# A change to a kernel

A Trainium2 kernel in raw Bass. Each change is traced through the code before it is run; then its result is given, and at the end why.

## The inputs

From the reference program:

~~~python
D_MODEL = 1024
BATCH = 1
SEQ = 512
DEPTH = 2
DEC_BATCH = 8
DEC_SEQ = 4
PAST_LEN = 4096
PAGE_SIZE = 128
N_HEADS = 4
HEAD_K = 128
HEAD_V = 128
MIX_K = N_HEADS * HEAD_K
MIX_V = N_HEADS * HEAD_V
CONV_W = 4
CONV_DIM = 2 * MIX_K + MIX_V
CHUNK = 64
N_BRANCH = 3
D_FF = -(-8 * D_MODEL // (3 * 256)) * 256
ROPE_BASE = 10000.0
EPS = 1e-6
F_TINY = 1e-30
_SPLITS = (('gdn_q', MIX_K), ('gdn_k', MIX_K), ('gdn_v', MIX_V), ('gdn_z', MIX_V),
           ('gdn_a', N_HEADS), ('gdn_b', N_HEADS),
           ('ret_q', MIX_K), ('ret_k', MIX_K), ('ret_v', MIX_V), ('ret_g', MIX_V),
           ('hg_q', MIX_K), ('hg_f', MIX_K), ('hg_i', MIX_V), ('hg_g', MIX_V),
           ('merge', N_BRANCH * D_MODEL))
N_IN = sum(s for _, s in _SPLITS)
kernel_name = 'hybrid_gdn_retnet_hgrn2_gated_merge_step'
_drawn_inputs = setup_inputs
def setup_inputs(seed: int = 0) -> dict:
    key = jax.random.key(seed)
    ks = jax.random.split(key, 32)
    f32 = jnp.float32
    def nrm(k, shape, s):
        return jax.random.normal(k, shape, f32) * s
    return {
        'x_prompt': nrm(ks[0], (BATCH, SEQ, D_MODEL), 1.0),
        'x_sample': nrm(ks[1], (DEC_BATCH, DEC_SEQ, D_MODEL), 1.0),
        'state_gdn': nrm(ks[2], (DEPTH, DEC_BATCH, N_HEADS, HEAD_K, HEAD_V), 0.1),
        'state_gdn_conv': nrm(ks[3], (DEPTH, DEC_BATCH, CONV_W - 1, CONV_DIM), 1.0),
        'state_ret': nrm(ks[4], (DEPTH, DEC_BATCH, N_HEADS, HEAD_K, HEAD_V), 0.1),
        'state_hgrn': nrm(ks[5], (DEPTH, DEC_BATCH, N_HEADS, HEAD_K, HEAD_V), 0.1),
        'c_prompt': nrm(ks[6], (BATCH, D_MODEL), 1.0),
        'c_sample': nrm(ks[7], (DEC_BATCH, D_MODEL), 1.0),
        'w_in': nrm(ks[8], (DEPTH, D_MODEL, N_IN), D_MODEL ** -0.5),
        'conv_w': nrm(ks[9], (DEPTH, CONV_W, CONV_DIM), CONV_W ** -0.5),
        'gdn_a_log': jnp.log(jax.random.uniform(ks[10], (DEPTH, N_HEADS), f32, 1.0, 16.0)),
        'gdn_dt_bias': nrm(ks[11], (DEPTH, N_HEADS), 0.1),
        'gdn_norm': 1.0 + nrm(ks[12], (DEPTH, HEAD_V), 0.02),
        'hgrn_lb': nrm(ks[13], (DEPTH, MIX_K), 0.5),
        'hgrn_norm': 1.0 + nrm(ks[14], (DEPTH, HEAD_V), 0.02),
        'w_branch': nrm(ks[15], (DEPTH, N_BRANCH, MIX_V, D_MODEL), MIX_V ** -0.5),
        'w_out': nrm(ks[16], (DEPTH, D_MODEL, D_MODEL), D_MODEL ** -0.5),
        'w_ada': nrm(ks[17], (DEPTH, D_MODEL, 6 * D_MODEL), 0.5 * D_MODEL ** -0.5),
        'b_ada': nrm(ks[18], (DEPTH, 6 * D_MODEL), 0.01),
        'norm_mix': 1.0 + nrm(ks[19], (DEPTH, D_MODEL), 0.02),
        'norm_ffn': 1.0 + nrm(ks[20], (DEPTH, D_MODEL), 0.02),
        'w_gate_up': nrm(ks[21], (DEPTH, D_MODEL, 2 * D_FF), D_MODEL ** -0.5),
        'w_down': nrm(ks[22], (DEPTH, D_FF, D_MODEL), D_FF ** -0.5),
        'final_norm': 1.0 + nrm(ks[23], (D_MODEL,), 0.02),
    }
def setup_inputs(seed=0):
    import zlib
    import numpy as np
    out = dict(_drawn_inputs(seed))
    spreads = {}
    factors = {'gdn_dt_bias': 4.085,
     'gdn_norm': 30.067,
     'hgrn_norm': 25.355,
     'norm_ffn': 7.09,
     'final_norm': 8.391}
    for name, (base, spread) in spreads.items():
        noise = np.random.default_rng([zlib.crc32(name.encode()), seed]).standard_normal(out[name].shape)
        drawn = base * np.exp(spread * noise) if base else spread * noise
        out[name] = __import__('jax').numpy.asarray(drawn.astype(out[name].dtype))
    for name, factor in factors.items():
        out[name] = (out[name] * factor).astype(out[name].dtype)
    return out
~~~

## The kernel

This version passes the check below. Parts that the changes do not touch are left out, as marked.

~~~python
from contextlib import ExitStack
import numpy as np
import concourse.bass as bass
from concourse import mybir
F32 = mybir.dt.float32
F32R = mybir.dt.float32r
U32 = mybir.dt.uint32
ALU = mybir.AluOpType
ACT = mybir.ActivationFunctionType
P = 128
D = 1024
DEPTH = 2
SEQ = 512
NS, LS = 8, 4
H = 4
DFF = 2816
CONV_W = 4
# ... lines 18 to 20 left out
KD = D // P
HALF, PH, SH = 272, 256, 16
T = 2 * HALF
NCH = SEQ // P
SW = NS * LS
SLOTS, SLOT_KT = 4, 4
# ... lines 27 to 29 left out
NCQ = 12
NJ = 1 + NS
# ... lines 32 to 34 left out
P_CONV = 0
P_NMIX = P_CONV + NCQ * CONV_W
P_NFFN = P_NMIX + KD
P_BADA = P_NFFN + KD
P_GNORM = P_BADA + 6 * KD
P_HNORM = P_GNORM + 1
P_ALOG = P_HNORM + 1
P_DT = P_ALOG + 1
P_W = P_DT + 1
# ... lines 44 to 48 left out
C_DRET = C_SIN + T
C_IRET = C_DRET + H * P
C_DRETS = C_IRET + H * P
# ... lines 52 to 61 left out
C_JOIN = C_SPR + 2 * P
C_ONE = C_JOIN + 16
C_W = C_ONE + P
C_RESET = C_W
C_ALL = C_RESET + T
def constants():
# ... lines 68 to 84 left out
    scale = P ** -0.5
    for h in range(H):
        decay = np.where(s <= t, np.exp(lg[h] * (t - s)), 0.0) * scale
        c[:, C_DRET + h * P:C_DRET + (h + 1) * P] = decay
        own = slice(h * SW, (h + 1) * SW)
# ... lines 90 to 114 left out
class Counts:
    def __init__(self, eng, own):
        self.eng, self.own, self.n = eng, own, {}
    def next(self, sem, n=1):
        self.n[sem] = self.n.get(sem, 0) + n
        self.eng.wait_ge(sem, self.n[sem])
    def peek(self, sem, ahead=1):
        self.eng.wait_ge(sem, self.n.get(sem, 0) + ahead)
    def skip(self, sem, n=1):
        self.n[sem] = self.n.get(sem, 0) + n
    def link(self, ins):
        self.n[self.own] = self.n.get(self.own, 0) + 1
        ins.then_inc(self.own, 1)
    def settle(self):
        self.eng.wait_ge(self.own, self.n[self.own])
def stream():
    tiles, slabs = [], []
    def add(name, i, source, kt):
        mine = []
        for first in range(0, kt, SLOT_KT):
# ... lines 135 to 138 left out
    def block(name, table, first, count):
# ... lines 140 to 167 left out
TILES, SLABS = stream()
BASE = {}
for at, (name, _, _) in enumerate(TILES):
# ... lines 171 to 179 left out
class Feed:
    def __init__(self, first):
        self.tile, self.step = first, 0
    def take(self, n, limit):
        while n and self.tile < limit:
            at = self.tile, self.step
# ... lines 186 to 196 left out
def last_slab(tile):
    return TILES[tile][2][-1][0]
def trunk(nc, consts_in, x_in, c_in, params_in, fnorm_in, lb_in, conv_in, w_first, w_ret, w_hg, w_merge, w_out,
          w_gu, w_dn, w_ada_first, w_ada, s_gdn, s_ret, s_hg, y_out, gdn_p, conv_out, ret_p, hg_p, gdn_s, ret_s, hg_s):
    ctx = ExitStack()
    def sb(name, shape, dt=F32):
        return ctx.enter_context(nc.sbuf_tensor(name, shape, dt))
    sems = {}
    def sig(name):
        if name not in sems:
            sems[name] = ctx.enter_context(nc.semaphore(name))
        return sems[name]
    X = sb("x", [P, KD, T])
    HH = sb("h_hi_lo", [P, 2, KD, T], F32R)
    raw = sb("w_raw", [P, SLOTS, SLOT_KT * P])
    whl = sb("w_hi_lo", [P, SLOTS, 2, SLOT_KT * P], F32R)
    C = sb("consts", [P, C_W])
    PRS = sb("params", [P, DEPTH, P_W])
    MOD = sb("mod", [P, 6 * KD, NJ])
# ... lines 216 to 218 left out
    ST = sb("state", [P, H, P])
# ... lines 220 to 222 left out
    SCG = sb("scale_gain", [P, KD, NJ])
# ... lines 224 to 227 left out
    with ExitStack() as plain:
        BR = plain.enter_context(nc.sbuf_tensor("tiles", [P, 32 * T], F32))
        R = plain.enter_context(nc.sbuf_tensor("scratch", [P, 16 * T], F32))
    with ExitStack() as split:
        AH = split.enter_context(nc.sbuf_tensor("ffn_hi_lo", [P, 2, KF, T], F32R))
        split.enter_context(nc.sbuf_tensor("between", [P, 18 * T], F32))
        OH = split.enter_context(nc.sbuf_tensor("o_hi_lo", [P, 2, H, T], F32R))
    GP = ctx.enter_context(nc.psum_tensor("gemm_psum", [P, 4, 512], F32))
    B = ctx.enter_context(nc.psum_tensor("mix_psum", [P, 4, 512], F32))
# ... lines 237 to 264 left out
    ones = C[:, C_ONE:C_W]
    join = C[:, C_JOIN:C_JOIN + NJ]
# ... lines 267 to 289 left out
    GQ, GK, GV, GZ = 0, 4, 8, 12
    RQ, RK, RV, RG = 16, 20, 24, 28
    KK, HQ, HF, HV, HG = 0, 4, 8, 12, 16
# ... lines 293 to 296 left out
        t.update(eg=t["u"], dt=t["t"], w=t["a"], uv=t["t"])
# ... lines 298 to 331 left out
    ADR = BR[:, 26 * T:26 * T + 2 * D]
    ADA_SLOTS = 7
    ADA_EARLY = 4
    ada_slot = [BR[:, 12 * T + i * D:12 * T + (i + 1) * D] for i in range(ADA_SLOTS)]
    ada_part = [R[:, 6640 + i * 512:7152 + i * 512] for i in range(2)]
    ADA_STEPS = (3, 5, 6)
# ... lines 338 to 344 stand in the diff
            return [({"first": w_first, "ret": w_ret, "hg": w_hg, "out": w_out}[name][l, i][:, a:b], 0)]
        m = int(name[-1])
        if name.startswith("gate"):
            if first == 0:
                return [(w_merge[l, m, i, 0][:, a:b], 0)]
            return [(w_merge[l, m, i, 0][:, a:6 * P], 0), (w_merge[l, m, i, 1][:, 0:2 * P], 6 * P - a)]
        if name.startswith("branch"):
            return [(w_merge[l, m, i, 1][:, 2 * P:6 * P], 0)]
# ... lines 353 to 359 stand in the diff
    buf_free = [sig("gemm_buffer_0_free"), sig("gemm_buffer_1_free")]
    full = [sig(f"bank_{i}_full") for i in range(4)]
    free = [sig(f"bank_{i}_free") for i in range(4)]
    own = {e: sig(f"{e}_steps") for e in ("vector", "scalar", "gpsimd", "tensor")}
    def gp(tile, p0=0, p1=P):
        return GP[p0:p1, tile % 2 * 2:tile % 2 * 2 + 2, 0:HALF]
    def bank4(b, n=H):
        return B[:, b, 0:n * P].rearrange("p (h t) -> p h t", h=n)
# ... lines 368 to 373 left out
    def packed(first):
        return flat(first).rearrange("p (h t) -> p h t", h=1)
# ... lines 376 to 379 left out
    def conditioned(pe, bank, at, w):
        for kk in range(KD):
            p0 = 32 * (kk % 4)
# ... lines 383 to 392 stand in the diff
            sp.dma_start(SCG[:, :, :], c_in[:, :, :]).then_inc(sig("c_landed"), 16)
# ... lines 394 to 406 stand in the diff
            act.activation(CS[:, :, 0:NJ], SCG[:, :, :], ACT.Silu).then_inc(sig("c_gated"), 1)
            act.wait_ge(sig("lb_shifted"), 1)
            act.activation(LB[:, :, :], LB[:, :, :], ACT.Exp).then_inc(sig("lb_exp"), 1)
            act.wait_ge(sig("x_landed"), 16)
            for i in range(KD):
                if i >= 2:
                    act.wait_ge(sig("first_summed"), i - 1)
                act.activation(sq_x[i % 2], X[:, i, :], ACT.Square).then_inc(sig("first_square"), 1)
            act.wait_ge(sig("first_summed"), KD)
            act.wait_ge(sig("constants_set"), 1)
            act.activation(halves(RSTD), B[:, 0:2, 0:HALF], ACT.Sqrt, scale=1.0 / D, bias=epsc).then_inc(sig("first_root"), 1)
            for i in range(4):
                act.wait_ge(sig("first_group_done"), i + 1)
                act.activation(ADR[:, i * 4 * P:(i + 1) * 4 * P], B[:, 2 + i % 2, :], ACT.Copy).then_inc(sig("first_copied"), 1)
        @block.tensor
        def _(pe):
            pe.wait_ge(sig("ones_landed"), 16)
            for i in range(KD):
                pe.wait_ge(sig("first_square"), i + 1)
                for h in range(2):
                    mm = pe.matmul(B[:, h, 0:HALF], ones, sq_x[i % 2][:, h * HALF:(h + 1) * HALF],
                                   start=i == 0, stop=i == KD - 1)
                mm.then_inc(sig("first_summed"), 1)
            pe.wait_ge(sig("c_gated"), 1)
            pe.wait_ge(sig("c_padded"), 1)
            for i in range(4):
                pe.wait_ge(sig(f"first_group_landed_{i}"), 16)
                if i >= 2:
# ... lines 435 to 445 stand in the diff
            k.link(dve.memset(epsc, EPS))
            k.link(dve.memset(onec, 1.0))
            k.settle()
            dve.nop().then_inc(sig("constants_set"), 1)
            dve.wait_ge(sig("lb_landed"), 16)
            top, tot = MISC[:, 8:8 + H], MISC[:, 12:12 + H]
            k.settle()
            k.link(dve.tensor_copy(top, LB[:, 0, :]))
            for l in range(1, DEPTH):
                k.settle()
                k.link(dve.tensor_tensor(top, top, LB[:, l, :], ALU.max))
            k.settle()
            dve.tensor_tensor(LB[:, :, :], LB[:, :, :], top.unsqueeze(1).broadcast_to([P, DEPTH, H]),
                              ALU.subtract).then_inc(sig("lb_shifted"), 1)
            dve.wait_ge(sig("lb_exp"), 1)
            k.link(dve.tensor_copy(tot, LB[:, 0, :]))
            for l in range(1, DEPTH):
                k.settle()
                k.link(dve.tensor_tensor(tot, tot, LB[:, l, :], ALU.add))
            k.settle()
            k.link(dve.reciprocal(tot, tot))
            k.settle()
            k.link(dve.tensor_tensor(LB[:, :, :], LB[:, :, :], tot.unsqueeze(1).broadcast_to([P, DEPTH, H]), ALU.mult))
            k.settle()
            k.link(dve.tensor_copy(top, LB[:, 0, :]))
            for l in range(1, DEPTH):
                k.settle()
                k.link(dve.tensor_tensor(LB[:, l, :], LB[:, l, :], LB[:, l - 1, :], ALU.add))
            k.settle()
            k.link(dve.tensor_tensor(LB[:, :, :], LB[:, :, :], top.unsqueeze(1).broadcast_to([P, DEPTH, H]),
                                     ALU.subtract))
# ... lines 477 to 492 stand in the diff
            def _(sp):
                k = Counts(sp, None)
# ... lines 495 to 509 stand in the diff
                def drain(limit):
                    fill(10 ** 6, limit)
                def load_states(n):
                    if n == 0:
                        sp.wait_ge(sig("stored_x"), 16)
                        sp.wait_ge(sig("h_ready"), KD)
                    else:
                        sp.wait_ge(sig("stored_sample"), 16 * H * n)
                    for h in range(H):
                        sp.dma_start(S8[:, h], (s_gdn, s_ret, s_hg)[n][l, :, h].rearrange("b k v -> k b v")
                                     ).then_inc(sig("states_landed"), 16)
                def store_prompt(n):
                    k.next(sig("prompt_state_done"))
                    sp.dma_start((gdn_p, ret_p, hg_p)[n][l].rearrange("h k v -> k h v"), ST[:, :, :]
                                 ).then_inc(sig("stored_prompt"), 16)
                def store_states(n):
                    for h in range(H):
                        k.next(sig("sample_state_done"))
                        sp.dma_start((gdn_s, ret_s, hg_s)[n][l, :, h].rearrange("b k v -> k b v"), S8[:, h]
                                     ).then_inc(sig("stored_sample"), 16)
                def load_ada(j):
                    s = j % ADA_SLOTS
# ... lines 532 to 538 stand in the diff
                ada = ADA_SLOTS
                for n in range(CONV_END):
                    load_slabs(last_slab(n) + SLOTS + 2)
                    if n == 0:
                        sp.wait_ge(sig("h_ready"), KD)
                        for j in range(ADA_EARLY, ADA_SLOTS):
                            load_ada(j)
                    for _ in ADA_STEPS if n else ():
# ... lines 547 to 552 left out
                sp.wait_ge(sig("conv_saved"), 1)
                sp.dma_start(conv_out[l], CONV1[:, :, :]).then_inc(sig("stored_conv"), 16)
                drain(RG_END)
# ... lines 556 to 558 left out
                drain(M0_END)
                store_prompt(1)
                drain(HG_END)
                store_states(1)
                load_states(2)
                drain(M1_END)
                store_prompt(2)
                drain(G2_END)
                store_states(2)
                fill(4 * H, BASE["out"])
                sp.wait_ge(sig("stored_sample"), 16 * H * 3)
                sp.dma_start(X[:, :, :], y_out[:, :, :]).then_inc(sig("x_back"), 16)
                fill(4 * H + KD, BASE["silu0"])
                if ahead:
# ... lines 573 to 592 stand in the diff
                def acquire(b):
                    k.next(free[b])
# ... lines 595 to 600 stand in the diff
                    if step == 0 and tile >= 2:
                        pe.wait_ge(buf_free[tile % 2], tile // 2)
                    if fresh:
                        k.next(fresh)
                    last = step == len(TILES[tile][2]) - 1
                    for p, (a, b) in enumerate(((0, 0), (0, 1), (1, 0))):
                        for h in range(2):
                            mm = pe.matmul(GP[:, 2 * (tile % 2) + h, 0:HALF], whl[:, n % SLOTS, a, j * P:(j + 1) * P],
                                           rhs[:, b, step, h * HALF:(h + 1) * HALF],
                                           start=step == 0 and p == 0, stop=last and p == 2)
                    if j == kt - 1:
                        mm.then_inc(slab_done, 1)
# ... lines 613 to 616 left out
                def drain(limit, fresh=None, count=0):
                    first = feed.tile
                    for tile, step in feed.take(10 ** 6, limit):
                        k_tile(tile, step, fresh if tile == first and step < count else None)
                def hcol(bank, h, w=P):
                    return B[:, bank, h * w:(h + 1) * w]
                def per_head(bank, product, done=None, n=H):
                    acquire(bank)
                    for h in range(n):
                        mm = product(h)
# ... lines 627 to 633 left out
                def x_sums():
# ... lines 635 to 640 left out
                    for h in range(2):
                        mm = pe.matmul(B[:, h, 0:HALF], ones, sq_x[1][:, h * HALF:(h + 1) * HALF], start=False, stop=True)
# ... lines 643 to 648 left out
                def four_sums(sq, j, first, last):
# ... lines 650 to 653 left out
                    for h in range(2):
                        for i in range(H):
                            mm = pe.matmul(B[32 * i:32 * i + 32, h, 0:HALF], hot[:, j, :], sq[i][:, h * HALF:(h + 1) * HALF],
# ... lines 657 to 665 left out
                def out_and_state(b0, qg, sc, kend, val):
                    acquire(b0)
                    for h in range(H):
                        pe.matmul(hcol(b0, h), ST[:, h, :], qg[h], start=True, stop=False)
                        mm = pe.matmul(hcol(b0, h), val[h], sc[:, h, :], start=False, stop=True)
                    mm.then_inc(full[b0], 1)
                    per_head(b0 + 1, lambda h: pe.matmul(hcol(b0 + 1, h), kend[h], val[h], start=True, stop=True))
                def read_states(bank, queries):
                    for half in range(2):
                        acquire(bank + half)
                        for h in range(H):
                            mm = pe.matmul(B[32 * h:32 * h + 32, bank + half, :], queries[:, h * SW:(h + 1) * SW],
                                           S8[:, h, 4 * half:4 * half + 4, :], start=True, stop=True, skip_group_check=True)
                        mm.then_inc(full[bank + half], 1)
                def pick(out, read, fresh):
                    o4 = out.rearrange("p (h b t) -> p h b t", h=H, b=NS)
                    for b in range(NS):
                        mm = pe.matmul(o4[:, :, b, :], read[:, b, :], pick_seq[:, :, b, :], start=fresh,
# ... lines 684 to 745 left out
                def ada_tile():
# ... lines 747 to 755 left out
                    mm = conditioned(pe, 3, slice(p0, p0 + P), w)
                    mm.then_inc(sig("ada_used"), 1)
                def ada_join(g):
# ... lines 759 to 761 left out
                    for j in range(g * ADA_LOT, min((g + 1) * ADA_LOT, 4 * KD)):
                        o = j % ADA_LOT * P
                        mm = pe.matmul(B[:, 2, j * NJ:(j + 1) * NJ], ada_part[g % 2][:, o:o + P], join, start=True, stop=True)
# ... lines 765 to 767 left out
                        k_tile(tile, step, sig("h_ready") if n == 0 else None)
# ... lines 769 to 836 left out
                def gdn_finish(c, limit):
# ... lines 838 to 848 left out
                    for h in range(H):
                        pe.matmul(hcol(b0 + 1, h), t["u"][:, h, :], t["v"][:, h, :], start=True, stop=False)
                        mm = pe.matmul(hcol(b0 + 1, h), t["w"][:, h, :], ST[:, h, :], start=False, stop=True)
# ... lines 852 to 927 left out
                def hg_level(lv, half):
                    m = 1 << lv
                    k.next(sig(f"hg_factors_{half}"))
                    bank = hg_bank(lv, half)
                    acquire(bank)
                    for j in range(2):
                        at = cols(2 * half + j)
                        for h in range(H):
                            o = (j * H + h) * 64
                            mm = pe.matmul(B[:, bank, o:o + 64].rearrange("p (n t) -> p n t", t=m), brt[:, KK + h, at],
# ... lines 938 to 945 left out
                def hg():
# ... lines 947 to 953 left out
                        turn(c, tiles_of(c, HV, 8), sig("values_turned"))
# ... lines 955 to 962 left out
                            turn(c, tiles_of(c, KK, 4), sig("keys_turned"))
                    fill(4, M1_END)
                    per_head(0, lambda h: pe.matmul(hcol(0, 0), flat(4), flat(0), start=True, stop=True), n=1)
                    turn(1, tiles_of(NCH, HV, 8), sig("values_turned"))
# ... lines 967 to 977 left out
                            turn(1, tiles_of(NCH, KK, 4), sig("keys_turned"))
# ... lines 979 to 982 left out
                    drain(M1_END)
                gdn()
                out_norm(0, RG_END)
                drain(RG_END)
                pe.wait_ge(sig("o_ready"), 2)
                ret()
                out_norm(1, HG_END)
                drain(HG_END)
                pe.wait_ge(sig("o_ready"), 4)
                hg()
                out_norm(2, G2_END)
                drain(G2_END)
                pe.wait_ge(sig("o_ready"), 6)
                drain(BASE["out"])
                drain(BASE["silu0"], sig("h_ready"), KD)
                if ahead:
                    for i in range(2):
                        ada_group_sum(i)
                x_sums()
                if ahead:
                    for i in range(2, 4):
# ... lines 1004 to 1010 stand in the diff
                drain(len(TILES), sig("act_ready"), KF)
                x_sums()
            @block.vector
            def _(dve):
                k = Counts(dve, own["vector"])
                def release(*banks):
                    k.settle()
                    for b in banks:
                        dve.nop().then_inc(free[b], 1)
                def say(name):
                    k.settle()
                    dve.nop().then_inc(sig(name), 1)
# ... lines 1023 to 1029 stand in the diff
                    k.next(sig("root_ready"))
                    release(0, 1)
                    k.link(dve.reciprocal(RSTD, RSTD))
# ... lines 1033 to 1043 stand in the diff
                    def samples(op, in0, m):
                        k.link(dve.tensor_tensor(YS.rearrange("p i (b t) -> p i b t", t=LS), in0,
                                                 bc(m[:, :, 1:].unsqueeze(3), [P, KD, NS, LS]), op))
                        k.settle()
                    scaled(0)
                    k.link(dve.tensor_tensor(split_samples(YS), columns(X), bc(sample(RSTD).unsqueeze(1), [P, KD, 2, SH]),
                                             ALU.mult))
                    k.settle()
                    by_b = YS.rearrange("p i (b t) -> p i b t", t=LS)
                    samples(ALU.mult, by_b, SCG[:, :, :])
                    samples(ALU.add, by_b, MOD[:, shift:shift + KD, :])
                    dve.nop().then_inc(sig("samples_ready"), 1)
                    scaled(1)
                    k.next(sig("samples_hi"))
                    k.link(dve.tensor_tensor(columns(HH[:, 1]), split_samples(YS), columns(HH[:, 0]).bitcast(F32), ALU.subtract))
                    k.settle()
                    for i in range(KD):
                        k.next(sig("h_hi"))
                        dve.scalar_tensor_tensor(out=prompt(HH[:, 1, i, :]), in0=prompt(YP[i % 2]),
                                                 scalar=MOD[:, shift + i, 0:1], in1=prompt(HH[:, 0, i, :]).bitcast(F32),
                                                 op0=ALU.add, op1=ALU.subtract).then_inc(sig("h_ready"), 1)
                        if i + 2 < KD:
                            dve.wait_ge(sig("h_ready"), h_base[0] + i + 1)
                            scaled(i + 2)
                    h_base[0] += KD
# ... lines 1069 to 1074 stand in the diff
                    k.link(dve.tensor_tensor(SCT[:, :].rearrange("p (a b t) -> p a b t", a=2, b=4),
                                             by_seq(src[:, :, PH:HALF]), bc(g4.unsqueeze(3), [P, 2, 4, LS]), ALU.mult))
                    k.settle()
                    k.link(dve.tensor_tensor(sample(xi), sample(xi), SCT[:, :].rearrange("p (a b) -> p a b", a=2), ALU.add))
                    k.link(dve.scalar_tensor_tensor(
                        out=prompt(xi), in0=src[:, :, 0:PH], scalar=MOD[:, gate + i, 0:1],
                        in1=prompt(xi), op0=ALU.mult, op1=ALU.add))
                    k.settle()
# ... lines 1083 to 1090 stand in the diff
                    dve.tensor_tensor(sq_sum, a, sq_x[i % 2], ALU.add).then_inc(sig("x_summed"), 1)
                    dve.wait_ge(sig("x_summed"), sum_base[0] + i)
                    if i == KD - 2:
                        sum_base[0] += KD - 2
                        k.skip(sig("x_square"))
                sum_base = [0]
                def rope(tile):
# ... lines 1098 to 1101 left out
                    dve.tensor_tensor(halves(out), gp(tile), halves(C[:, C_COS:C_SIN]), ALU.mult
                                      ).then_inc(buf_free[tile % 2], 1)
                    k.link(dve.tensor_tensor(tmp, tmp, C[:, C_SIN:C_DRET], ALU.mult))
                    k.settle()
                    dve.tensor_tensor(out, out, tmp, ALU.add).then_inc(sig("rope_slot_free"), 1)
# ... lines 1107 to 1141 left out
                def drain(limit):
                    fill(10 ** 6, limit)
                for b in range(4):
                    dve.nop().then_inc(free[b], 1)
                dve.nop().then_inc(sig("rope_slot_free"), 2)
                dve.nop().then_inc(sig("merge_slot_free"), 2)
                def modulation(first, count):
                    k.link(dve.tensor_tensor(
# ... lines 1150 to 1159 stand in the diff
                k.next(sig("a_exp"))
                k.link(dve.tensor_scalar(neg_a, neg_a, -1.0, None, ALU.mult))
                for i in range(2):
                    k.link(dve.memset(XP[i][:, 0:3], 0.0))
# ... lines 1164 to 1167 left out
                dve.tensor_copy(halves(ABROW), gp(0, 0, 64)).then_inc(buf_free[0], 1)
# ... lines 1169 to 1173 left out
                def gate_args():
                    dve.wait_ge(buf_free[0], 1)
# ... lines 1176 to 1249 left out
                for first in (GK, GQ):
                    for half in range(2):
                        src, x = four_banks(), half_of(first, half)
# ... lines 1253 to 1279 left out
                def sample_outputs(n, limit):
# ... lines 1281 to 1294 left out
                    first = (GQ, RQ, HQ)[n]
# ... lines 1296 to 1303 left out
                def sample_states(n, half):
# ... lines 1305 to 1307 left out
                    for h in range(H):
                        k.next(full[h])
                        if n == 1:
                            at = S8[:, h, 4 * half:4 * half + 4, :].rearrange("p b v -> p (b v)")
# ... lines 1312 to 1322 left out
                def out_norm(n, limit):
                    o, z = ((GQ, GZ), (RQ, RG), (HQ, HG))[n]
                    k.settle()
                    if n == 1:
                        say("outputs_ready")
                        for i in range(H):
                            src, b = bank_pair(i)
# ... lines 1330 to 1341 left out
                    gain = {0: PR[:, P_GNORM:P_GNORM + 1], 1: 1.0, 2: PR[:, P_HNORM:P_HNORM + 1]}[n]
                    if n == 0:
                        dve.wait_ge(sig("stored_conv"), 16)
                    for half in range(2):
                        src, zi = four_banks(), half_of(z, half)
# ... lines 1347 to 1357 left out
                def low_part(z, half):
                    k.next(sig("o_hi"))
                    at = slice(half * HALF, (half + 1) * HALF)
# ... lines 1361 to 1488 left out
                def ret_scores(c):
                    nh, t, b0 = ret_parts(c)
                    at = C_DRETS if c == NCH else C_DRET
# ... lines 1492 to 1538 left out
                def hg():
# ... lines 1540 to 1556 left out
                    for lv in range(LEVELS):
                        for half in range(2):
                            bank = hg_bank(lv, half)
# ... lines 1560 to 1567 left out
                    dve.tensor_tensor(sq, sq, sf, ALU.mult).then_inc(sig("hg_sample_factors"), 1)
# ... lines 1569 to 1581 left out
                drain(RG_END)
                k.settle()
                dve.wait_ge(sig("stored_prompt"), 16)
                ret()
                out_norm(1, HG_END)
                drain(HG_END)
                k.settle()
                dve.wait_ge(sig("stored_prompt"), 32)
                hg()
                out_norm(2, G2_END)
                drain(G2_END)
                def low_merged(i):
                    k.next(sig("m_hi"))
                    dve.tensor_tensor(HH[:, 1, i, :], MG[:, i, :], HH[:, 0, i, :].bitcast(F32), ALU.subtract
                                      ).then_inc(sig("h_ready"), 1)
                for i in range(KD):
                    branch(BASE["branch2"] + i, 2)
                    say("merged")
                    if i:
                        low_merged(i - 1)
                low_merged(KD - 1)
                h_base[0] += KD
# ... lines 1604 to 1620 stand in the diff
                        wait_tile(tile)
                        k.link(dve.tensor_tensor(halves(FT[:, 1, :]), gp(tile), halves(FT[:, 0, :]), ALU.mult))
                        k.settle()
                        dve.nop().then_inc(buf_free[tile % 2], 1)
                        dve.nop().then_inc(sig("ffn_slot_free"), 1)
                        k.link(dve.tensor_copy(AH[:, 0, i, :], FT[:, 1, :]))
                        k.settle()
                        k.link(dve.tensor_tensor(AH[:, 1, i, :], FT[:, 1, :], AH[:, 0, i, :].bitcast(F32), ALU.subtract))
                        say("act_ready")
                    for i in range(KD):
                        add_gated(BASE[f"down{f}"] + i, 5 * KD, f == 1)
                norm()
            @block.scalar
            def _(act):
                k = Counts(act, own["scalar"])
# ... lines 1636 to 1642 stand in the diff
                def early_table():
                    f(MISC[:, 5:6], epsc, ACT.Sqrt)
                def root(rows, scale, sums):
                    early_table()
                    k.next(sig(sums))
                    f(halves(rows), B[:, 0:2, 0:HALF], ACT.Sqrt, scale=scale, bias=epsc).then_inc(sig("root_ready"), 1)
                x_base = [0]
                def x_squares():
                    for i in range(KD):
                        k.next(sig("x_tile_ready"))
                        if i >= 2:
                            act.wait_ge(sig("x_summed"), x_base[0] + max(1, i - 2))
                        f(sq_x[i % 2], X[:, i, :], ACT.Square).then_inc(sig("x_square"), 1)
                    x_base[0] += KD - 2
                def copy_group(i):
                    k.next(sig("ada_group_used"))
                    f(ADR[:, i * 4 * P:(i + 1) * 4 * P], B[:, 2 + i % 2, :], ACT.Copy).then_inc(free[2 + i % 2], 1)
# ... lines 1660 to 1671 left out
                def evacuate(tile):
                    name, i, _ = TILES[tile]
# ... lines 1674 to 1678 left out
                        f(halves(tmp[64:P, :]), gp(tile, 0, 64), ACT.Copy).then_inc(sig("swapped"), 1)
# ... lines 1680 to 1705 left out
                def drain(limit):
                    fill(10 ** 6, limit)
# ... lines 1708 to 1716 left out
                def conv_input(n):
# ... lines 1718 to 1804 left out
                def masked_values(n):
# ... lines 1806 to 1878 left out
                def out_norm(n, limit):
# ... lines 1880 to 1891 left out
                    for half in range(2):
                        k.next(sig("o_value"))
                        z, at = (GZ, RG, HG)[n], slice(half * HALF, (half + 1) * HALF)
# ... lines 1895 to 1963 left out
                drain(HG_END)
                hg()
                out_norm(2, G2_END)
                drain(G2_END)
                for i in range(KD):
                    k.next(sig("merged"))
                    f(HH[:, 0, i, :], MG[:, i, :], ACT.Copy).then_inc(sig("m_hi"), 1)
# ... lines 1971 to 1974 left out
                root(RSTD, 1.0 / D, "x_sums")
                if ahead:
# ... lines 1977 to 1979 left out
                for half in range(2):
                    for i in range(KF):
                        k.next(sig("ffn_slot_free"))
# ... lines 1983 to 1989 stand in the diff
            for i in range(KD):
                dve.scalar_tensor_tensor(out=X[:, i, :], in0=X[:, i, :], scalar=FN[:, i:i + 1], in1=RSTD,
                                         op0=ALU.mult, op1=ALU.mult).then_inc(sig("y_ready"), 1)
        @block.sync
        def _(sp):
            for i in range(KD):
                sp.wait_ge(sig("y_ready"), i + 1)
                sp.dma_start(y_out[:, i, :], X[:, i, :]).then_inc(sig("stored_y"), 16)
            sp.wait_ge(sig("stored_y"), 16 * KD)
# ... lines 1999 to 2073 left out
~~~

## The check

Each version is built for the chip and then run in the instruction-level simulator with its race detector on. The run must end, and the outputs must be finite and agree with the reference within bounds. A version can fail by a data race, a semaphore race, a deadlock, NaN or inf, wrong values, a read of memory that it has not written, or a refusal by the build. The simulator fills memory that was never written with NaN and refuses most reads of bytes that still belong to an earlier tile.

## Change 1, to the kernel above

~~~diff
--- before.py
+++ after.py
@@ -338,7 +338,8 @@
     ADA_LOT = len(ADA_STEPS)
     ADA_LOTS = -(-4 * KD // ADA_LOT)
     PAIRS = ((0, 1), (2, 3))
-    def load_parts(l, n):
+    def load_parts(n):
+        l, n = divmod(n, len(SLABS))
         (name, i), first, kt = SLABS[n]
         a, b = first * P, (first + kt) * P
         if name in ("first", "ret", "hg", "out"):
@@ -353,7 +354,8 @@
         return [({"gu": w_gu, "dn": w_dn}[name[:2]][l, m, i][:, a:b], 0)]
     landed = [sig(f"slab_landed_{i}") for i in range(SLOTS)]
     landed_by, total = [], [0] * SLOTS
-    for n, ((name, _), first, _) in enumerate(SLABS):
+    for n in range(DEPTH * len(SLABS)):
+        (name, _), first, _ = SLABS[n % len(SLABS)]
         total[n % SLOTS] += 32 if name.startswith("gate") and first else 16
         landed_by.append(total[n % SLOTS])
     hi_done, split_done, slab_done = sig("weights_hi"), sig("weights_split"), sig("slab_done")
@@ -383,10 +385,31 @@
             mm = pe.matmul(B[p0:p0 + 32, bank, at], CS[:, kk, :], w[:, kk, :], start=kk < 4, stop=kk >= 4,
                            skip_group_check=True)
         return mm
-    def join_first(pe):
-        for i in range(2 * KD):
-            mm = pe.matmul(B[:, 2, i * NJ:(i + 1) * NJ], ADR[:, i * P:(i + 1) * P], join, start=True, stop=True)
+    def join_group(pe, bank, g):
+        for i in range(4 * g, 4 * g + 4):
+            mm = pe.matmul(B[:, bank, i * NJ:(i + 1) * NJ], ADR[:, i * P:(i + 1) * P], join, start=True, stop=True)
         return mm
+    def first_modulation(dve, k, bank, PR):
+        k.link(dve.tensor_tensor(MOD[:, 0:2 * KD, :], B[:, bank, 0:2 * KD * NJ].rearrange("p (i j) -> p i j", j=NJ),
+                                 PR[:, P_BADA:P_BADA + 2 * KD].unsqueeze(2).broadcast_to([P, 2 * KD, NJ]), ALU.add))
+        k.settle()
+    def scale_and_gain(dve, k, scale, gain):
+        k.link(dve.scalar_tensor_tensor(
+            out=SCG[:, :, :], in0=MOD[:, scale:scale + KD, :], scalar=1.0,
+            in1=gain.unsqueeze(2).broadcast_to([P, KD, NJ]), op0=ALU.add, op1=ALU.mult))
+        k.settle()
+    def load_slab(sp, n):
+        for src, o in load_parts(n):
+            sp.dma_start(raw[:, n % SLOTS, o:o + src.shape[-1]], src).then_inc(landed[n % SLOTS], 16)
+    def split_slab(pool, n):
+        words = SLABS[n % len(SLABS)][2] * P
+        if n >= SLOTS:
+            pool.wait_ge(slab_done, n - SLOTS + 1)
+        pool.wait_ge(landed[n % SLOTS], landed_by[n])
+        src, hi, lo = raw[:, n % SLOTS, 0:words], whl[:, n % SLOTS, 0, 0:words], whl[:, n % SLOTS, 1, 0:words]
+        pool.tensor_tensor(hi, src, ones[:, 0:1].broadcast_to([P, words]), ALU.mult).then_inc(hi_done, 1)
+        pool.wait_ge(hi_done, n + 1)
+        pool.tensor_tensor(lo, src, hi.bitcast(F32), ALU.subtract).then_inc(split_done, 1)
     with nc.Block() as block:
         @block.sync
         def _(sp):
@@ -394,13 +417,20 @@
             sp.dma_start(LB[:, :, :], lb_in[:, :, :]).then_inc(sig("lb_landed"), 16)
             sp.dma_start(C[:, C_JOIN:C_W], consts_in[:, C_JOIN:C_W]).then_inc(sig("ones_landed"), 16)
             sp.dma_start(X[:, :, :], x_in[:, :, :]).then_inc(sig("x_landed"), 16)
+            sp.dma_start(PRS[:, :, :], params_in[:, :, :].rearrange("l p w -> p l w")).then_inc(sig("params_landed"), 16)
             for i in range(4):
                 sp.dma_start(ada_group[i], w_ada_first[0, i]).then_inc(sig(f"first_group_landed_{i}"), 16)
-            sp.dma_start(PRS[:, :, :], params_in[:, :, :].rearrange("l p w -> p l w")).then_inc(sig("params_landed"), 16)
+            for n in range(SLOTS):
+                load_slab(sp, n)
             sp.dma_start(FN[:, :], fnorm_in[:, :]).then_inc(sig("fnorm_landed"), 16)
             sp.dma_start(C[:, 0:C_JOIN], consts_in[:, 0:C_JOIN]).then_inc(sig("consts_landed"), 16)
             for s in ("consts_landed", "params_landed", "fnorm_landed"):
                 sp.wait_ge(sig(s), 16)
+        @block.gpsimd
+        def _(pool):
+            pool.wait_ge(sig("ones_landed"), 16)
+            for n in range(SLOTS):
+                split_slab(pool, n)
         @block.scalar
         def _(act):
             act.wait_ge(sig("c_landed"), 16)
@@ -435,11 +465,16 @@
                     pe.wait_ge(sig("first_copied"), i - 1)
                 conditioned(pe, 2 + i % 2, slice(0, 4 * P), ada_group[i].rearrange("p (k m) -> p k m", k=KD)
                             ).then_inc(sig("first_group_done"), 1)
+                if i == 0:
+                    pe.wait_ge(sig("first_root"), 1)
+                else:
+                    pe.wait_ge(sig("first_copied"), i)
+                    join_group(pe, 0, i - 1)
             pe.wait_ge(sig("first_copied"), 4)
-            join_first(pe).then_inc(sig("first_joined"), 1)
+            join_group(pe, 0, 3).then_inc(sig("first_joined"), 1)
         @block.vector
         def _(dve):
-            k = Counts(dve, own["vector"])
+            k = Counts(dve, sig("first_steps"))
             k.link(dve.memset(MISC[:, :], 0.0))
             dve.memset(CS[:, :, NJ:], 0.0).then_inc(sig("c_padded"), 1)
             k.settle()
@@ -477,16 +512,31 @@
             dve.wait_ge(sig("first_root"), 1)
             k.link(dve.reciprocal(RSTD, RSTD))
             dve.wait_ge(sig("first_joined"), 1)
-            k.link(dve.tensor_copy(MOD[:, 0:2 * KD, :], B[:, 2, 0:2 * KD * NJ].rearrange("p (i j) -> p i j", j=NJ)))
-            k.settle()
-    def clear():
-        engines = (nc.sync, nc.scalar, nc.vector, nc.gpsimd, nc.tensor)
-        for i, s in enumerate(sems.values()):
+            dve.wait_ge(sig("params_landed"), 16)
+            first_modulation(dve, k, 0, PRS[:, 0, :])
+            scale_and_gain(dve, k, KD, PRS[:, 0, P_NMIX:P_NMIX + KD])
+    mixer_signals = [sig(name) for name in (
+        "a_exp", "ada_lot_copied", "ada_lot_joined", "ada_used", "branch_ready", "chunk_ready", "conv_done", "conv_input",
+        "conv_landed", "conv_saved", "conv_slot_free", "decay_args", "decay_ready", "decayed_keys_0", "decayed_keys_1",
+        "eg_ready", "gate_args", "gate_cols", "gate_exps", "gate_logs", "gate_rows_ready", "gated_q_ready",
+        "hg_factors_0", "hg_factors_1", "hg_sample_factors", "keys_turned", "m_hi", "masked_values", "merge_slot_free",
+        "merged", "o_hi", "o_ready", "o_value", "outputs_final", "outputs_ready", "prompt_state_done", "reset_landed",
+        "rope_slot_free", "rows_ready", "sample_state_done", "square_ready", "state_ready", "states_landed",
+        "stored_sample", "stored_x", "sums_done", "swapped", "ut_copied", "values_turned", "x_back")]
+    mixer_signals += [sig(f"ada_landed_{i}") for i in range(ADA_SLOTS)]
+    layer_signals = [sig(name) for name in (
+        "act_ready", "ada_group_used", "ada_turned", "ffn_slot_free", "h_hi", "h_ready", "root_ready", "samples_hi",
+        "samples_ready", "stored_conv", "stored_prompt", "x_square", "x_summed", "x_sums", "x_tile_ready", "y_scaled")]
+    layer_signals += [sig(f"ada_group_landed_{i}") for i in range(4)] + buf_free + full + free + list(own.values())
+    def clear_layer():
+        engines = (nc.sync, nc.scalar, nc.gpsimd, nc.tensor)
+        for i, s in enumerate(layer_signals):
             engines[i % len(engines)].sem_clear(s)
         nc.all_engine_barrier()
-    clear()
     for l in range(DEPTH):
         ahead = l + 1 < DEPTH
+        slab_base = l * len(SLABS)
+        slab_end = min(slab_base + len(SLABS) + SLOTS, DEPTH * len(SLABS))
         PR = PRS[:, l, :]
         with nc.Block() as block:
             @block.sync
@@ -495,15 +545,13 @@
                 sp.dma_start(CONV0[:, :, :], conv_in[l]).then_inc(sig("conv_landed"), 16)
                 sp.dma_start(y_out[:, :, :], X[:, :, :]).then_inc(sig("stored_x"), 16)
                 feed = Feed(ROWS_END)
-                at = [0]
+                at = [slab_base + SLOTS]
                 def load_slabs(upto):
-                    while at[0] < min(upto, len(SLABS)):
+                    while at[0] < min(slab_base + upto, slab_end):
                         n = at[0]
                         at[0] += 1
-                        if n >= SLOTS:
-                            sp.wait_ge(split_done, n - SLOTS + 1)
-                        for src, o in load_parts(l, n):
-                            sp.dma_start(raw[:, n % SLOTS, o:o + src.shape[-1]], src).then_inc(landed[n % SLOTS], 16)
+                        sp.wait_ge(split_done, n - SLOTS + 1)
+                        load_slab(sp, n)
                 def fill(n, limit):
                     for tile, step in feed.take(n, limit):
                         load_slabs(TILES[tile][2][step][0] + 2 * SLOTS)
@@ -532,7 +580,6 @@
                     if j >= ADA_SLOTS:
                         sp.wait_ge(sig("ada_used"), j - ADA_SLOTS + 1)
                     sp.dma_start(ada_slot[s], w_ada[l, j]).then_inc(sig(f"ada_landed_{s}"), 16)
-                load_slabs(SLOTS)
                 sp.dma_start(RESET, consts_in[:, C_RESET:C_RESET + T]).then_inc(sig("reset_landed"), 16)
                 for j in range(ADA_EARLY):
                     load_ada(j)
@@ -573,20 +620,18 @@
                     sp.wait_ge(sig("h_ready"), 2 * KD)
                     for i in range(4):
                         sp.dma_start(ada_group[i], w_ada_first[l + 1, i]).then_inc(sig(f"ada_group_landed_{i}"), 16)
+                if ahead:
+                    drain(BASE["silu1"])
+                    sp.wait_ge(sig("h_ready"), 3 * KD)
+                    for s in mixer_signals:
+                        sp.sem_clear(s)
                 drain(len(TILES))
                 sp.wait_ge(sig("stored_conv"), 16)
                 sp.wait_ge(sig("stored_prompt"), 16 * 3)
             @block.gpsimd
             def _(pool):
-                for n, (_, _, kt) in enumerate(SLABS):
-                    words = kt * P
-                    if n >= SLOTS:
-                        pool.wait_ge(slab_done, n - SLOTS + 1)
-                    pool.wait_ge(landed[n % SLOTS], landed_by[n])
-                    src, hi, lo = raw[:, n % SLOTS, 0:words], whl[:, n % SLOTS, 0, 0:words], whl[:, n % SLOTS, 1, 0:words]
-                    pool.tensor_tensor(hi, src, ones[:, 0:1].broadcast_to([P, words]), ALU.mult).then_inc(hi_done, 1)
-                    pool.wait_ge(hi_done, n + 1)
-                    pool.tensor_tensor(lo, src, hi.bitcast(F32), ALU.subtract).then_inc(split_done, 1)
+                for n in range(slab_base + SLOTS, slab_end):
+                    split_slab(pool, n)
             @block.tensor
             def _(pe):
                 k = Counts(pe, own["tensor"])
@@ -595,6 +640,7 @@
                 def k_tile(tile, step, fresh=None):
                     name = TILES[tile][0]
                     n, j, kt = TILES[tile][2][step]
+                    n += slab_base
                     rhs = OH if name.startswith("branch") else AH if name.startswith("down") else HH
                     if j == 0:
                         pe.wait_ge(split_done, n + 1)
@@ -1004,7 +1050,9 @@
                         ada_group_sum(i)
                     acquire(2)
                     k.peek(free[3])
-                    join_first(pe).then_inc(sig("ada_turned"), 1)
+                    for i in range(4):
+                        mm = join_group(pe, 2, i)
+                    mm.then_inc(sig("ada_turned"), 1)
                 drain(BASE["down0"], sig("h_ready"), KD)
                 drain(BASE["silu1"], sig("act_ready"), KF)
                 drain(BASE["down1"])
@@ -1023,7 +1071,7 @@
                 def bc(ap, shape):
                     return ap.broadcast_to(shape)
                 def wait_tile(tile):
-                    dve.wait_ge(slab_done, last_slab(tile) + 1)
+                    dve.wait_ge(slab_done, slab_base + last_slab(tile) + 1)
                 def wait_evacuated(tile):
                     dve.wait_ge(buf_free[tile % 2], tile // 2 + 1)
                 def norm():
@@ -1033,11 +1081,7 @@
                     k.settle()
                 def split_samples(x):
                     return x.rearrange("p i (a t) -> p i a t", a=2)
-                def modulate(shift, scale, gain):
-                    k.link(dve.scalar_tensor_tensor(
-                        out=SCG[:, :, :], in0=MOD[:, scale:scale + KD, :], scalar=1.0,
-                        in1=bc(PR[:, gain:gain + KD].unsqueeze(2), [P, KD, NJ]), op0=ALU.add, op1=ALU.mult))
-                    k.settle()
+                def modulate(shift):
                     def scaled(i):
                         dve.scalar_tensor_tensor(out=prompt(YP[i % 2]), in0=prompt(X[:, i, :]), scalar=SCG[:, i, 0:1],
                                                  in1=prompt(RSTD), op0=ALU.mult, op1=ALU.mult).then_inc(sig("y_scaled"), 1)
@@ -1069,6 +1113,8 @@
                 h_base = [0]
                 def add_gated(tile, gate, squares=False):
                     i = TILES[tile][1]
+                    if squares and i >= 2:
+                        sum_square(i - 1)
                     wait_tile(tile)
                     xi, src = X[:, i, :], gp(tile)
                     g4 = MOD[:, gate + i, 1:].rearrange("p (a b) -> p a b", a=2)
@@ -1083,8 +1129,6 @@
                     dve.nop().then_inc(buf_free[tile % 2], 1)
                     if squares:
                         dve.nop().then_inc(sig("x_tile_ready"), 1)
-                        if i >= 2:
-                            sum_square(i - 1)
                 def sum_square(i):
                     k.next(sig("x_square"), 2 if i == 1 else 1)
                     a = sq_x[0] if i == 1 else sq_sum
@@ -1150,10 +1194,7 @@
                         MOD[:, first:first + count, :], B[:, 2, 0:count * NJ].rearrange("p (i j) -> p i j", j=NJ),
                         bc(PR[:, P_BADA + first:P_BADA + first + count].unsqueeze(2), [P, count, NJ]), ALU.add))
                     release(2)
-                k.link(dve.tensor_tensor(MOD[:, 0:2 * KD, :], MOD[:, 0:2 * KD, :],
-                                         bc(PR[:, P_BADA:P_BADA + 2 * KD].unsqueeze(2), [P, 2 * KD, NJ]), ALU.add))
-                k.settle()
-                modulate(0, KD, P_NMIX)
+                modulate(0)
                 k.link(dve.tensor_copy(LBC[:, 0, :], LB[:, l, :]))
                 k.settle()
                 k.link(dve.tensor_scalar(LBC[:, 1, :], LBC[:, 0, :], -1.0, 1.0, ALU.mult, ALU.add))
@@ -1604,17 +1645,19 @@
                 dve.wait_ge(sig("x_back"), 16)
                 for i in range(KD):
                     add_gated(BASE["out"] + i, 2 * KD, True)
-                dve.wait_ge(slab_done, last_slab(BASE["silu0"] - 1) + 1)
+                dve.wait_ge(slab_done, slab_base + last_slab(BASE["silu0"] - 1) + 1)
+                scale_and_gain(dve, k, 4 * KD, PR[:, P_NFFN:P_NFFN + KD])
                 norm()
-                modulate(3 * KD, 4 * KD, P_NFFN)
+                modulate(3 * KD)
                 if ahead:
                     k.next(sig("ada_turned"))
-                    k.link(dve.tensor_copy(MOD[:, 0:2 * KD, :], B[:, 2, 0:2 * KD * NJ].rearrange("p (i j) -> p i j", j=NJ)))
+                    first_modulation(dve, k, 2, PRS[:, l + 1, :])
                     release(2)
+                    scale_and_gain(dve, k, KD, PRS[:, l + 1, P_NMIX:P_NMIX + KD])
                 dve.nop().then_inc(sig("ffn_slot_free"), 1)
                 for f in range(2):
                     if f:
-                        dve.wait_ge(slab_done, last_slab(BASE["silu1"] - 1) + 1)
+                        dve.wait_ge(slab_done, slab_base + last_slab(BASE["silu1"] - 1) + 1)
                     for i in range(KF):
                         tile = BASE[f"silu{f}"] + 2 * i + 1
                         wait_evacuated(tile - 1)
@@ -1636,7 +1679,7 @@
                 def f(out, in_, func, **kw):
                     return act.activation(out, in_, func, **kw)
                 def wait_tile(tile):
-                    act.wait_ge(slab_done, last_slab(tile) + 1)
+                    act.wait_ge(slab_done, slab_base + last_slab(tile) + 1)
                 def squares(tiles, slots):
                     for tile, slot in zip(tiles, slots):
                         f(slot, tile, ACT.Square).then_inc(sig("square_ready"), 1)
@@ -1983,7 +2026,8 @@
                         take(BASE[f"silu{half}"] + 2 * i, FT[:, 0, :], ACT.Silu)
                 x_squares()
                 root(RSTD, 1.0 / D, "x_sums")
-        clear()
+        if ahead:
+            clear_layer()
     with nc.Block() as block:
         @block.vector
         def _(dve):
~~~

### Trace

1. The hunks in order.
 - `load_parts(n)` and `landed_by` use a global slab index over both layers.
 - `join_first` becomes `join_group(pe, bank, g)`. New helpers are `first_modulation` (MOD, PR), `scale_and_gain` (SCG), `load_slab` and `split_slab` (raw, whl, `landed`, `hi_done`, `split_done`, `slab_done`).
 - First block: params load earlier, slabs 0 to 3 are loaded and split, joins go to bank 0 per group, DVE counts on `first_steps`, and MOD and SCG are finished there.
 - `clear()` is dropped after the first block and after the last layer. `layer_signals` are cleared after layer 0, and `mixer_signals` by SP inside layer 0.
 - SP, Pool, PE, DVE and ACT add `slab_base` to slab numbers.
 - `add_gated` calls `sum_square(i - 1)` at its start.
 - `modulate(shift)` no longer forms SCG; layer 0 prepares layer 1's MOD and SCG.

2. Slab indices. Let S = len(SLABS). First block: SP loads n=0..3 and Pool waits `landed[n % SLOTS]` for `landed_by[n]`, with no `slab_done` wait since n<4. Layer 0: `at = [slab_base + SLOTS]` = 4 and Pool runs `range(4, S+4)`. Slab 4 reloads raw slot 0 after `split_done` ≥ 1, and Pool overwrites whl slot 0 after `slab_done` ≥ 1. Does SP reach S+3? The last step asks for S-1+8, capped by `min(slab_base + upto, slab_end)` to S+4. Slab S+3 waits `split_done` ≥ S; its split waits `slab_done` ≥ S, which PE's last layer-0 slab gives. Layer 1 starts at S+4 on both sides and ends at 2S. No slab is loaded twice or skipped.

3. Does PE read the slot that Pool wrote, even if S is not a multiple of 4? `n += slab_base` stands before both `pe.wait_ge(split_done, n + 1)` and `whl[:, n % SLOTS, ...]`, so the slot is global on both sides. The printed `wait_tile` of DVE and ACT and the printed direct `slab_done` waits all carry the base. `buf_free` waits stay layer-relative, and `buf_free` is in `layer_signals`. `landed`, `hi_done`, `split_done` and `slab_done` are in neither clear list, which matches the cumulative counts. Gate slabs with two DMAs need 32 on their slot, which `total` adds; the next load on that slot waits for the split, so no partial fill of two DMAs can satisfy one wait.

4. Pool's new early work reads `ones`, loaded by the `ones_landed` DMA, and raw, guarded by `landed`. Its operands are SBUF only; no PSUM is involved. Lo waits `hi_done` ≥ n+1 after hi. That also meets the Trainium skill's warning in the GPSIMD engine reference that consecutive Pool instructions are not a barrier between cores.

5. Bank 0 joins. The bank holds the X sums that ACT reads in `first_root`. PE trips: i=0 puts group 0 in bank 2, then waits `first_root`. i=1 puts group 1 in bank 3, waits `first_copied` 1, and joins group 0 into bank 0, columns 0 to 35. i=2 puts a group in bank 2 after `first_copied` ≥ 1, waits for 2, and joins group 1. i=3 waits for 2, fills bank 3, waits for 3, and joins group 2. Group 3 follows `first_copied` 4. The output ends at column 16·9=144, within 512. Does a `start=True` harm earlier columns? The Trainium skill's PSUM page says such a matmul clears bits, not data, and no join accumulates, so values stay.

 Cycle check: ACT issues the root before any copy, and the root needs `first_summed` 8 and `constants_set`, neither behind the joins. PE's wait after group 0 therefore closes.

6. DVE in the first block. It waits `first_joined` and `params_landed` before reading bank 0 and PRS. SCG held c; ACT's Silu read of it ended before `c_gated`, PE waited on `c_gated`, and DVE waits on PE's last join. That orders the SCG overwrite. `first_modulation` settles before `scale_and_gain` reads MOD, and the latter settles too. MOD in both layers now already has the bias; the old add at layer start is removed, so it is not applied twice.

7. Does anything in the layer depend on the removed first clear? `own["vector"]` is untouched in the first block because the counter is now `first_steps`. The other first-block names (`first_*`, `c_*`, `lb_*`, `*_landed` of inputs) occur in neither list and are not reused in the printed layer code. The removed clear also held a barrier. The earlier code cleared semaphores on arbitrary engines directly after the Block, before that barrier, and passed the race detector, so the end of a Block already orders the engines.

8. The clear inside layer 0. SP waits `h_ready` ≥ 3·KD. DVE raises it KD times in `modulate(0)`, KD in `low_merged` and KD in `modulate(3 * KD)`; the third set follows `norm`, hence ACT's `root_ready`, hence PE's `x_sums`. By then DVE, ACT and PE have passed their mixer code in program order.

 Can an increment nobody waits for arrive late? The last `rope_slot_free` comes from DVE, a strict FIFO by the Trainium skill, long before `h_ready`. The last `ada_used` comes from PE, whose matmuls complete in program order, before `x_sums`. DMA signals: `stored_sample` is waited to 16·H·3 by SP, `x_back` by DVE, `stored_x` by SP. Waits for `reset_landed` and `conv_landed` stand in left-out lines.

9. Is a listed mixer signal used after that point? The printed feed-forward code uses, beside the slab signals and among others, `act_ready`, `ffn_slot_free`, `x_tile_ready`, `x_square`, `x_summed`, `x_sums`, `root_ready`, `h_ready`, `h_hi`, `samples_*`, `y_scaled`, `ada_group_*`, `ada_turned`, `free` and `buf_free`; these are all layer signals, cleared after the Block with a barrier before layer 1. The lists are disjoint and cover the per-layer names printed. SP's own stall cannot cycle: slabs up to the start of `silu1` plus lookahead are already requested, and the third `h_ready` set needs only tiles up to `out` and loads such as `x_back` and the `ada_group` loads, which SP issues before the stall.

10. `sum_square` moved. At i=2 it waits `x_square` 2; ACT's squares 0 and 1 need only tiles 0 and 1. At i=3 `sum_square(2)` needs square 2, which needs tile 2 and `x_summed` 1, both done. At i=7 `sum_square(6)` needs square 6, so `x_tile_ready` 7 and `x_summed` 4; sums 1 to 5 are done. Square 7 needs `x_summed` 5 and the new tile, then goes to PE. Indices 1..6 and the total are the same as before, and no cycle forms. The second pass has base 6 on both sides.

11. SCG reuse. `modulate(3 * KD)` ends after DVE waited for every `h_hi`, which ACT gives after reading YP, so all `scaled` reads of SCG are finished. Then layer 1's MOD[0:16] is written; the feed-forward still reads MOD only at gate 5·KD. `release(2)` follows the settled PSUM read. Before layer 0's and layer 1's feed-forward norm, `scale_and_gain(4 * KD)` overwrites the SCG of the finished mixer norm, and its MOD columns were needed at the same place before, with only `norm()` between.

12. No fault was found. The riskiest access is SP's clear of mixer semaphores while other engines run; `sp.wait_ge(sig("h_ready"), 3 * KD)` closes it through `root_ready` and `x_sums`. What remains open is a name or `slab_done` wait in left-out lines. The forecast is a pass.

Verdict before the run: it passes the check (chance of passing: 84 in 100).

### Result

The version passed the check. It also gave the right result on a Trainium2 chip.

## Why change 1 passed

A near version failed with a semaphore race:

~~~text
SemaphoreRace: SP (I-805) clears semaphore 193:x_back from 16 to 0 and is not ordered after DVE (I-14250)'s wait for it >= 16, which this update can make false again: on hardware the wait may pass before that, after it, or never.
~~~

From that version to this one:

~~~diff
--- before.py
+++ after.py
@@ -621,4 +621,7 @@
                     for i in range(4):
                         sp.dma_start(ada_group[i], w_ada_first[l + 1, i]).then_inc(sig(f"ada_group_landed_{i}"), 16)
+                if ahead:
+                    drain(BASE["silu1"])
+                    sp.wait_ge(sig("h_ready"), 3 * KD)
                     for s in mixer_signals:
                         sp.sem_clear(s)
~~~

The riskiest place is SP's clear of `mixer_signals` inside layer 0, while other engines still run. In the near version that clear stood directly after the `ada_group` loads, behind `sp.wait_ge(sig("h_ready"), 2 * KD)`. DVE brings `h_ready` to that count with `low_merged(KD - 1)`, and only later issues `dve.wait_ge(sig("x_back"), 16)`. So nothing ordered SP's clear after DVE's wait, which is the pair the message names: SP's clear of `x_back` from 16 to 0 against DVE's wait for >= 16.

This version adds `drain(BASE["silu1"])` and `sp.wait_ge(sig("h_ready"), 3 * KD)`. The third KD increments come from `modulate(3 * KD)`, which DVE reaches only after its `x_back` wait, the `add_gated` tiles and `norm()`. `norm()` waits for `root_ready`, hence for ACT's root and PE's `x_sums`, so those engines too have left their printed mixer code. The per-layer signals that the printed feed-forward part still uses are in `layer_signals`, cleared after the Block and before a barrier; the slab signals are in neither list and keep counting.

The rule comes from the message: a clear must be ordered after every wait that it could make false again.

The trace in hindsight. The forecast was right. Step 8 decided it: it counted the three sets of KD `h_ready` increments and put the mixer waits of DVE, ACT and PE before the third; step 12 named that wait as the guard. Step 8 left the waits for `reset_landed` and `conv_landed` to left-out lines, and step 11 took from left-out lines that ACT raises `h_hi` after it reads YP. The simulator pass settles these for the checker, and the chip gave the right result in its run. The near message confirms that 2 * KD of `h_ready` comes too early for `x_back`; the repair added the `drain` and the 3 * KD wait together, so the two runs do not separate their effects. The trace had not compared the count 2 * KD with 3 * KD.

To carry over. When semaphore clears move from a barrier into one engine's running stream, check for each cleared semaphore that the count waited for is raised after its last wait on every other engine: here 3 * KD of `h_ready` lies after DVE's `x_back` wait, and 2 * KD does not.
